# A change to a kernel

A Trainium2 kernel in Tile for eight cores. Each change is traced through the code before it is run; then its result is given, and at the end why.

## The inputs

From the reference program:

~~~python
D_MODEL = 1024
BATCH = 1
SEQ = 1024
DEPTH = 1
HEAD_DIM = 64
N_Q_HEADS = 8
N_KV_HEADS = 2
GROUP = N_Q_HEADS // N_KV_HEADS
WINDOW = 128
BLOCK = 128
ATTN_WIDTH = N_Q_HEADS * HEAD_DIM
KV_WIDTH = N_KV_HEADS * HEAD_DIM
CONV_WIDTH_CH = 512
CONV_TAPS = 3
MIX_WIDTH = ATTN_WIDTH + CONV_WIDTH_CH
IN_WIDTH = ATTN_WIDTH + 2 * KV_WIDTH + 3 * CONV_WIDTH_CH
D_FF = 2816
EPS = 1e-6
NEG_INF = -1e30
kernel_name = "hybrid_swa_sink_shortconv_convffn"
_drawn_inputs = setup_float32
def setup_float32(seed: int = 0) -> dict:
    key = jax.random.key(0)
    ks = jax.random.split(key, 16)
    f = jnp.float32
    L = DEPTH
    def gain(k, n):
        return jnp.ones((L, n), f) + 0.05 * jax.random.normal(k, (L, n), f)
    return {
        "x": jax.random.normal(ks[0], (BATCH, SEQ, D_MODEL), f),
        "attn_norm_w": gain(ks[1], D_MODEL),
        "w_in": jax.random.normal(ks[2], (L, D_MODEL, IN_WIDTH), f) * D_MODEL ** -0.5,
        "q_norm_w": gain(ks[3], HEAD_DIM),
        "k_norm_w": gain(ks[4], HEAD_DIM),
        "sinks": 0.5 * jax.random.normal(ks[5], (L, N_Q_HEADS), f),
        "conv_mix_w": jax.random.normal(ks[6], (L, CONV_TAPS, CONV_WIDTH_CH), f) * CONV_TAPS ** -0.5,
        "attn_out_norm_w": gain(ks[7], ATTN_WIDTH),
        "conv_out_norm_w": gain(ks[8], CONV_WIDTH_CH),
        "w_out": jax.random.normal(ks[9], (L, MIX_WIDTH, D_MODEL), f) * MIX_WIDTH ** -0.5,
        "ffn_norm_w": gain(ks[10], D_MODEL),
        "w_up": jax.random.normal(ks[11], (L, D_MODEL, 2 * D_FF), f) * D_MODEL ** -0.5,
        "ffn_conv_w": jax.random.normal(ks[12], (L, CONV_TAPS, 2 * D_FF), f) * CONV_TAPS ** -0.5,
        "w_down": jax.random.normal(ks[13], (L, D_FF, D_MODEL), f) * D_FF ** -0.5,
    }
def setup_float32(seed=0):
    import zlib
    import numpy as np
    out = dict(_drawn_inputs(seed))
    spreads = {}
    factors = {'sinks': 8.0}
    for name, (base, spread) in spreads.items():
        noise = np.random.default_rng([zlib.crc32(name.encode()), seed]).standard_normal(out[name].shape)
        drawn = base * np.exp(spread * noise) if base else spread * noise
        out[name] = __import__('jax').numpy.asarray(drawn.astype(out[name].dtype))
    for name, factor in factors.items():
        out[name] = (out[name] * factor).astype(out[name].dtype)
    return out
def setup_inputs():
    return {k: jnp.asarray(v).astype(jnp.bfloat16) for k, v in setup_float32(0).items()}
~~~

## The kernel

This version passes the check below.

~~~python
from contextlib import ExitStack
import ml_dtypes
import numpy as np
from concourse import bass, mybir
from concourse.libnrt import (
    PhysicalAddress,
    get_dma_mask_from_physical,
    logical_to_physical_core_id,
)
BF = mybir.dt.bfloat16
F32 = mybir.dt.float32
ALU = mybir.AluOpType
ACTF = mybir.ActivationFunctionType
AX = mybir.AxisListType
ET = mybir.EngineType
EPS = 1e-6
NEG = -1e30
C_MASK, C_IDP, C_COL = 128, 384, 512
def input_shard_spec():
    return {"w_down": (None, "hbm", None)}
def _tables():
    q = np.arange(128)[:, None]
    k = np.arange(256)[None, :]
    rel = q + 128 - k
    band = (rel >= 0) & (rel < 128)
    tab = np.zeros((8, 128, 514), np.float32)
    tab[:, :, 0:128] = np.eye(128)
    for r in range(8):
        tab[r, :, C_MASK:C_IDP] = np.where(band & ((k >= 128) | (r > 0)), 0.0, NEG)
        tab[r, :, C_IDP:C_COL] = np.eye(128) * (r > 0)
        tab[r, :, C_COL] = r % 2
        tab[r, :, C_COL + 1] = 1 - r % 2
    return tab.astype(ml_dtypes.bfloat16)
def _peer(arm, rank):
    base = arm.logical - arm.logical % 8
    phys = logical_to_physical_core_id(base + rank, 0, trn_type="TRN2")
    pa = PhysicalAddress.from_phys(phys)
    return pa, get_dma_mask_from_physical(arm.pa.phys, phys)
def kernel(tc, ins, outs):
    nc = tc.nc
    out = outs[0][0]
    x_d = ins["x"][0]
    win_d = ins["w_in"][0].rearrange("(kt p) f -> p kt f", p=128)
    wup_d = ins["w_up"][0].rearrange("(kt p) f -> p kt f", p=128)
    wdn_d = ins["w_down"][0].rearrange("(j p) f -> p j f", p=128)
    wout_d = ins["w_out"][0].rearrange("(k p) f -> p k f", p=128)
    tab_d = nc.inline_tensor(_tables(), name="const_tab")
    sp_pid = nc.sync.partition_id()
    gp_pid = nc.gpsimd.partition_id()
    dv_pid = nc.vector.partition_id()
    ac_pid = nc.scalar.partition_id()
    sp_h, gp_h = sp_pid % 2, gp_pid % 2
    with ExitStack() as es:
        sb = es.enter_context(tc.sbuf_pool(name="sb", bufs=1))
        wk = es.enter_context(tc.sbuf_pool(name="wk", bufs=2))
        jk = es.enter_context(tc.sbuf_pool(name="jk", bufs=1))
        fw = es.enter_context(tc.sbuf_pool(name="fw", bufs=3))
        pone = es.enter_context(tc.psum_pool(name="pone", bufs=8))
        T = lambda shape, dt, name: sb.tile(shape, dt, name=name)
        bank = lambda shape, dt, name: pone.tile(shape, dt, name=name, tag="one")
        hal = T([128, 8, 2], BF, "hal")
        h2m = T([128, 8, 130], BF, "h2m")
        dr = T([128, 2, 512], BF, "dr")
        gath = T([128, 8, 1024], BF, "gath")
        ctab = T([128, 514], BF, "ctab")
        ident = ctab[:, 0:128]
        mask = ctab[:, C_MASK:C_IDP]
        identp = ctab[:, C_IDP:C_COL]
        colt = T([128, 2], F32, "colt")
        ones = T([128, 128], BF, "ones")
        sinkb = T([128, 8], F32, "sinkb")
        nsink = T([128, 8], F32, "nsink")
        prmA = T([8, 128], BF, "prmA")
        prmB = T([22, 128], BF, "prmB")
        prmC = T([74, 128], BF, "prmC")
        gA = T([128, 8], F32, "gA")
        gM = T([128, 22], F32, "gM")
        gB = gM[:, 2:22]
        gC = T([128, 74], F32, "gC")
        gqk = T([128, 1], F32, "gqk")
        eps = T([128, 1], F32, "eps")
        eps64 = T([128, 1], F32, "eps64")
        dgw = T([128, 12, 128], BF, "dgw")
        ind = T([128, 2], BF, "ind")
        rq8 = T([128, 8], F32, "rq8")
        sqT = T([128, 4, 128], BF, "sqT")
        warm = T([128, 512], BF, "warm")
        x = [T([128, 1024], BF, f"x{t}") for t in range(2)]
        hT = T([128, 8, 130], BF, "hT")
        hP = T([128, 8, 128], BF, "hP")
        kbd = T([128, 2, 2, 256], BF, "kbd")
        vv = T([128, 2, 2, 65], BF, "vv")
        qT = T([128, 4, 128], BF, "qT")
        P = T([128, 8, 256], BF, "P")
        PT = T([128, 8, 2, 128], BF, "PT")
        a = T([128, 8, 64], BF, "a")
        aT = T([128, 4, 128], BF, "aT")
        c_ = T([128, 4, 128], BF, "c_")
        zz = T([128, 4, 130], BF, "zz")
        bgs = T([128, 4, 128], BF, "bgs")
        sqc = T([128, 4, 128], BF, "sqc")
        cw = T([128, 4, 128], BF, "cw")
        x1 = T([128, 1024], BF, "x1")
        h2o = T([128, 8, 130], BF, "h2o")
        hsend = T([128, 8, 2], BF, "hsend")
        act = T([128, 11, 2, 128], BF, "act")
        dsend = T([128, 2, 512], BF, "dsend")
        xr = T([128, 1024], F32, "xr")
        wkv = T([128, 8, 256], BF, "wkv")
        wq = T([128, 8, 512], BF, "wq")
        wcv = [T([128, 8, 3, 256], BF, f"wcv{i}") for i in range(2)]
        wo = T([128, 8, 1024], BF, "wo")
        wup = [T([128, 8, 1408], BF, f"wup{i}") for i in range(2)]
        wdn = T([128, 11, 1024], BF, "wdn")
        nc.vector.memset(warm[:], 0.0)
        nc.vector.memset(hal[:], 0.0)
        nc.vector.memset(eps[:], EPS)
        nc.vector.memset(eps64[:], 64 * EPS)
        nc.vector.memset(ind[:], 0.0)
        nc.vector.memset(ind[0:64, 0:1], 1.0)
        nc.vector.memset(ind[64:128, 1:2], 1.0)
        nc.vector.memset(h2o[:, :, 0:2], 0.0)
        nc.vector.memset(ones[:], 1.0)
        nc.vector.memset(kbd[:], 0.0)
        nc.vector.memset(vv[:, :, :, 64:65], 1.0)
        nc.scalar.preload_act_table_set("natural_log_exp_and_others")
        paced = []
        def load(out_, in_, depth=3):
            d = nc.sync.dma_start(out=out_, in_=in_)
            if len(paced) >= depth:
                tc.add_manual_dep(
                    d.ins,
                    paced[-depth].ins.name,
                    mybir.DependencyInfo(mybir.DependencyClass.Sync, mybir.DependencyReason.DATA),
                    reason="bounded load backlog",
                )
            paced.append(d)
        gload = lambda out_, in_: nc.gpsimd.dma_start(out=out_, in_=in_)
        nc.scalar.dma_start(out=ctab[:], in_=tab_d[bass.ds(ac_pid, 1), :, :].rearrange("a p f -> (a p) f"))
        nc.sync.dma_start(out=x[0][:], in_=x_d[bass.ds(sp_pid * 128, 128), :])
        nc.sync.dma_start(out=x[1][:], in_=x_d[bass.ds((sp_pid + 7) % 8 * 128, 128), :])
        rows = lambda ap: ap.rearrange("(k p) -> k p", p=128)
        gload(prmA[0:8, :], rows(ins["attn_norm_w"][0]))
        for i, nm in ((0, "q_norm_w"), (1, "k_norm_w")):
            gload(
                prmB[i : i + 1, :].rearrange("o (r d) -> o r d", r=2),
                ins[nm][0:1, :].unsqueeze(1).to_broadcast([1, 2, 64]),
            )
        gload(sinkb[:], ins["sinks"][0].partition_broadcast(128))
        gload(prmB[10:22, :], ins["conv_mix_w"][0].rearrange("t (k p) -> (t k) p", p=128))
        gload(prmB[2:6, :], rows(ins["attn_out_norm_w"][0]))
        gload(prmB[6:10, :], rows(ins["conv_out_norm_w"][0]))
        gload(prmC[0:8, :], rows(ins["ffn_norm_w"][0]))
        for i in range(2):
            for t3 in range(3):
                r0 = 8 + i * 33 + t3 * 11
                gload(prmC[r0 : r0 + 11, :], rows(ins["ffn_conv_w"][0, t3, bass.ds(gp_h * 1408 + i * 2816, 1408)]))
        load(wkv[:], win_d[:, :, 512:768])
        for i in range(2):
            load(wq[:, :, i * 256 : i * 256 + 256], win_d[:, :, i * 256 : i * 256 + 256])
        for i in range(2):
            for n, c0 in enumerate((1280, 1792, 768)):
                load(wcv[i][:, :, n, :], win_d[:, :, c0 + i * 256 : c0 + i * 256 + 256])
        for i in range(4):
            load(wo[:, i * 2 : i * 2 + 2, :], wout_d[:, i * 2 : i * 2 + 2, :])
        def load_up(j0):
            nj = min(2, 11 - j0)
            for i in range(2):
                load(
                    wup[i][:, :, j0 * 128 : (j0 + nj) * 128],
                    wup_d[:, :, bass.ds(sp_h * 1408 + (i * 2816 + j0 * 128), nj * 128)],
                    depth=2,
                )
        for j0 in range(0, 4, 2):
            load_up(j0)
        def rsqrt(dst, src, scale, bias=eps):
            nc.scalar.activation(dst, src, ACTF.Ln, scale=scale, bias=bias[:])
            nc.scalar.activation(dst, dst, ACTF.Exp, scale=-0.5)
        def diag(scale, name, base=ident):
            d = wk.tile([128, 128], BF, name=name)
            nc.scalar.activation(d[:], base, ACTF.Copy, scale=scale)
            return d
        def T_mm(xt, dg):
            pd = bank([128, 4, 128], F32, "psTd")
            pe = bank([128, 1, 128], F32, "psTe")
            pa = bank([128, 3, 128], F32, "psTa")
            for k in range(8):
                ps, i = (pd, k) if k < 4 else (pa, k - 4) if k < 7 else (pe, 0)
                nc.tensor.matmul(ps[:, i, :], lhsT=xt[:, k * 128 : k * 128 + 128], rhs=dg, start=True, stop=True)
            return pd, pe, pa
        def T_out(banks, gain, dstT, tok0, tail="both"):
            pd, pe, pa = banks
            ts = slice(tok0, tok0 + 128)
            wide = lambda ps, k0, k1: nc.vector.tensor_tensor(
                dstT[:, k0:k1, ts], ps[:], gain[:, k0:k1].unsqueeze(2).to_broadcast([128, k1 - k0, 128]), ALU.mult
            )
            wide(pd, 0, 4)
            if tail != "late":
                for k in range(4, 7):
                    nc.scalar.activation(dstT[:, k, ts], pa[:, k - 4, :], ACTF.Copy, scale=gain[:, k : k + 1])
            if tail == "late":
                wide(pa, 4, 7)
            if tail in ("act", "late"):
                nc.scalar.activation(dstT[:, 7, ts], pe[:, 0, :], ACTF.Copy, scale=gain[:, 7:8])
            else:
                nc.vector.tensor_scalar(dstT[:, 7, ts], pe[:, 0, :], gain[:, 7:8], None, ALU.mult)
        sss = {}
        def x_sq(t):
            ss = sss[t] = T([128, 1], F32, f"ss_{t}")
            if t == 0:
                sd = wk.tile([128, 1], F32, name="sd")
                junk = jk.tile([128, 512], BF, name="junkd")
                junka = jk.tile([128, 1024], BF, name="junka")
                nc.scalar.activation(junka[:, 0:512], x[0][:, 0:512], ACTF.Square, accum_out=ss[:])
                half = x[0][:, 512:1024]
                nc.vector.tensor_tensor_reduce(junk[:], half, half, 1.0, 0.0, ALU.mult, ALU.add, sd[:])
                nc.vector.tensor_tensor(ss[:], ss[:], sd[:], ALU.add)
            else:
                junka = jk.tile([128, 1024], BF, name="junka")
                nc.scalar.activation(junka[:], x[1][:], ACTF.Square, accum_out=ss[:])
            rsqrt(ss[:], ss[:], 1.0 / 1024)
        def halo():
            d2 = wk.tile([128, 2], BF, name="d2")
            nc.vector.tensor_scalar(d2[:], identp[:, 126:128], sss[1][:], None, ALU.mult)
            ps = bank([128, 8, 2], F32, "psH")
            for k in range(8):
                nc.tensor.matmul(ps[:, k, :], lhsT=x[1][:, k * 128 : k * 128 + 128], rhs=d2[:], start=True, stop=True)
            nc.vector.tensor_tensor(hT[:, :, 0:2], ps[:], gA[:].unsqueeze(2).to_broadcast([128, 8, 2]), ALU.mult)
        kvp, sqk = {}, {}
        rk = T([128, 2, 2], F32, "rk")
        def kv_mm(b):
            ps = kvp[b] = bank([128, 2, 2, 64], F32, "pskv")
            for k in range(8):
                nc.tensor.matmul(
                    ps[:].rearrange("p a g d -> p (a g d)"),
                    lhsT=hT[:, k, 2:130] if b else hP[:, k, :],
                    rhs=wkv[:, k, :],
                    start=(k == 0),
                    stop=(k == 7),
                )
        def k_sq(b):
            sq = wk.tile([128, 2, 64], F32, name="sqk")
            nc.scalar.activation(sq[:], kvp[b][:, 0], ACTF.Square, scale=1.0 if b else sss[1][:])
            nc.vector.tensor_reduce(rk[:, b, :], sq[:], AX.X, ALU.add)
        def v_out(b):
            nc.scalar.activation(vv[:, b, :, 0:64], kvp[b][:, 1], ACTF.Copy, scale=1.0 if b else sss[1][:])
        kn = T([128, 2, 2, 2, 64], BF, "kn")
        def k_norm(b):
            if b == 0:
                nc.vector.tensor_scalar(rk[:, 0, :], rk[:, 0, :], sss[1][:], None, ALU.mult)
            nc.vector.tensor_tensor(
                kn[:, b],
                kvp[b][:, 0].unsqueeze(2).to_broadcast([128, 2, 2, 64]),
                rk[:, b, :].unsqueeze(2).unsqueeze(3).to_broadcast([128, 2, 2, 64]),
                ALU.mult,
            )
        def k_T():
            pks = [bank([128, 2, 128], BF, "pk") for _ in range(4)]
            for b in (1, 0):
                for g in range(2):
                    for i in range(2):
                        nc.tensor.transpose(pks[2 * g + i][:, b, :], kn[:, b, g].rearrange("p c d -> p (c d)"), ident)
            for g in range(2):
                for i in range(2):
                    pp = slice(i * 64, i * 64 + 64)
                    src = pks[2 * g + i][pp].rearrange("p b r -> p (b r)")
                    if i == 0:
                        nc.vector.tensor_scalar(kbd[pp, g, i, :], src, gqk[pp, :], None, ALU.mult)
                    else:
                        nc.scalar.activation(kbd[pp, g, i, :], src, ACTF.Copy, scale=gqk[pp, :])
        qps = {}
        def q_mm(h):
            ps = qps[h] = bank([128, 2, 128], F32, "psq")
            for i in range(2):
                hp = 2 * h + i
                for k in range(8):
                    nc.tensor.matmul(
                        ps[:, i, :], lhsT=wq[:, k, hp * 128 : hp * 128 + 128], rhs=hT[:, k, 2:130], start=(k == 0), stop=(k == 7)
                    )
        def q_out(h):
            nc.scalar.activation(qT[:, 2 * h : 2 * h + 2, :], qps[h][:], ACTF.Copy)
        def q_sq(h):
            nc.scalar.activation(sqT[:, 2 * h : 2 * h + 2, :], qps[h][:], ACTF.Square)
        def q_norm():
            ps = bank([128, 4, 2], F32, "psr")
            for hp in range(4):
                nc.tensor.matmul(ps[:, hp, :], lhsT=sqT[:, hp, :], rhs=ind[:], start=True, stop=True)
            rsqrt(rq8[:], ps[:].rearrange("p a b -> p (a b)"), 1.0, eps64)
        m8 = T([128, 8], F32, "m8")
        nm = T([128, 8], F32, "nm")
        rl = T([128, 8], F32, "rl")
        Ss = {}
        def att_S(hp):
            S = Ss[hp] = bank([128, 2, 256], F32, "S")
            nc.tensor.matmul(S[:], lhsT=qT[:, hp, :], rhs=kbd[:, hp // 2], start=True, stop=False)
            nc.tensor.matmul(S[:], lhsT=ident, rhs=mask.unsqueeze(1).to_broadcast([128, 2, 256]), start=False, stop=True)
        def att_max(hp):
            hs = slice(2 * hp, 2 * hp + 2)
            nc.vector.tensor_reduce(m8[:, hs], Ss[hp][:], AX.X, ALU.max)
        def att_nm1(hp):
            hs = slice(2 * hp, 2 * hp + 2)
            nc.vector.scalar_tensor_tensor(nm[:, hs], m8[:, hs], -1.0, rq8[:, hs], ALU.mult, ALU.mult)
        def att_nm2(hp):
            hs = slice(2 * hp, 2 * hp + 2)
            nc.vector.tensor_tensor(nm[:, hs], nm[:, hs], nsink[:, hs], ALU.min)
        def att_exp(hp):
            for i in range(2):
                hd = 2 * hp + i
                hc = slice(hd, hd + 1)
                nc.scalar.activation(P[:, hd, :], Ss[hp][:, i, :], ACTF.Exp, bias=nm[:, hc], scale=rq8[:, hc])
        def att_P(hp):
            hs = slice(2 * hp, 2 * hp + 2)
            pP = bank([128, 2, 2, 128], BF, "pP")
            for i in range(2):
                for b in range(2):
                    nc.tensor.transpose(pP[:, i, b, :], P[:, 2 * hp + i, b * 128 : b * 128 + 128], ident)
            nc.vector.tensor_copy(PT[:, hs], pP[:])
        e8 = T([128, 8], F32, "e8")
        def att_den():
            nc.vector.tensor_tensor(e8[:], sinkb[:], nm[:], ALU.add)
            nc.scalar.activation(e8[:], e8[:], ACTF.Exp)
        rA = T([128, 1], F32, "rA")
        rC = T([128, 1], F32, "rC")
        def att_O():
            O = [bank([128, 4, 65], F32, "O") for _ in range(2)]
            for hd in range(8):
                for b in range(2):
                    nc.tensor.matmul(
                        O[hd // 4][:, hd % 4, :], lhsT=PT[:, hd, b, :], rhs=vv[:, b, hd // 4, :], start=(b == 0), stop=(b == 1)
                    )
            hs = [slice(4 * g, 4 * g + 4) for g in range(2)]
            for g in range(2):
                nc.vector.tensor_tensor(rl[:, hs[g]], O[g][:, :, 64], e8[:, hs[g]], ALU.add)
            nc.vector.reciprocal(rl[:], rl[:])
            for g in range(2):
                nc.vector.tensor_tensor(
                    a[:, hs[g], :], O[g][:, :, 0:64], rl[:, hs[g]].unsqueeze(2).to_broadcast([128, 4, 64]), ALU.mult
                )
        def att_r():
            junk = jk.tile([128, 512], BF, name="junk")
            nc.scalar.activation(junk[:], a[:].rearrange("p a d -> p (a d)"), ACTF.Square, accum_out=rA[:])
            rsqrt(rA[:], rA[:], 1.0 / 512)
        def att_T():
            pa = bank([128, 4, 128], BF, "pa")
            for i in range(4):
                nc.tensor.transpose(pa[:, i, :], a[:, 2 * i : 2 * i + 2, :].rearrange("p a d -> p (a d)"), ident)
            nc.vector.tensor_tensor(aT[:], pa[:], gB[:, 0:4].unsqueeze(2).to_broadcast([128, 4, 128]), ALU.mult)
        cps = {}
        def conv_in(h, n):
            lo = 2 if n == 2 else 0
            ps = cps[h, n] = bank([128, 2, 130 - lo], F32, "psc")
            for c in range(2):
                for k in range(8):
                    nc.tensor.matmul(
                        ps[:, c, :],
                        lhsT=wcv[h][:, k, n, c * 128 : c * 128 + 128],
                        rhs=hT[:, k, lo:130],
                        start=(k == 0),
                        stop=(k == 7),
                    )
        def conv_zc(h, on_act):
            hs = slice(2 * h, 2 * h + 2)
            if on_act:
                nc.scalar.activation(zz[:, hs, :], cps[h, 0][:], ACTF.Copy)
            else:
                nc.vector.tensor_copy(zz[:, hs, :], cps[h, 0][:])
        def conv_zm(h):
            hs = slice(2 * h, 2 * h + 2)
            nc.vector.tensor_tensor(zz[:, hs, :], zz[:, hs, :], cps[h, 1][:], ALU.mult)
        def conv_bg(h):
            nc.scalar.activation(bgs[:, 2 * h : 2 * h + 2, :], cps[h, 2][:], ACTF.Copy)
        def conv_taps(h):
            ps = cps[h, 3] = bank([128, 2, 128], F32, "psy")
            for c in range(2):
                ct = 2 * h + c
                for tap in range(3):
                    nc.tensor.matmul(
                        ps[:, c, :], lhsT=dgw[:, tap * 4 + ct, :], rhs=zz[:, ct, tap : tap + 128], start=(tap == 0), stop=(tap == 2)
                    )
        def conv_out(h):
            hs = slice(2 * h, 2 * h + 2)
            nc.vector.tensor_tensor(c_[:, hs, :], cps[h, 3][:], bgs[:, hs, :], ALU.mult)
            nc.gpsimd.tensor_tensor(sqc[:, hs, :], c_[:, hs, :], c_[:, hs, :], ALU.mult)
            nc.scalar.activation(cw[:, 2 * h, :], c_[:, 2 * h, :], ACTF.Copy, scale=gB[:, 4 + 2 * h : 5 + 2 * h])
            nc.vector.tensor_scalar(cw[:, 2 * h + 1, :], c_[:, 2 * h + 1, :], gB[:, 5 + 2 * h : 6 + 2 * h], None, ALU.mult)
        def conv_norm():
            psn = bank([128, 1], F32, "psn")
            for ct in range(4):
                nc.tensor.matmul(psn[:], lhsT=sqc[:, ct, :], rhs=ones[:, 0:1], start=(ct == 0), stop=(ct == 3))
            rsqrt(rC[:], psn[:], 1.0 / 512)
        def proj(src, w0, po, ks):
            if not po:
                po += [bank([128, 512], F32, "psW") for _ in range(2)]
            for n in range(2):
                for i in ks:
                    nc.tensor.matmul(
                        po[n][:], lhsT=src[:, i, :], rhs=wo[:, w0 + i, n * 512 : n * 512 + 512], start=(i == 0), stop=(i == 3)
                    )
        def stage_xa(po):
            for n in range(2):
                ns = slice(n * 512, n * 512 + 512)
                nc.vector.scalar_tensor_tensor(xr[:, ns], po[n][:], rA[:], x[0][:, ns], ALU.mult, ALU.add)
        def stage_x1(po):
            ss3 = wk.tile([128, 4], F32, name="ss3")
            for m, (n, lo, w) in enumerate(((0, 0, 512), (1, 0, 256), (1, 256, 256))):
                ns = slice(n * 512 + lo, n * 512 + lo + w)
                nc.vector.scalar_tensor_tensor(x1[:, ns], po[n][:, lo : lo + w], rC[:], xr[:, ns], ALU.mult, ALU.add)
                junk = jk.tile([128, 512], BF, name="junk")
                nc.scalar.activation(junk[:, 0:w], x1[:, ns], ACTF.Square, accum_out=ss3[:, m : m + 1])
            c = 1.0 / 1024
            nc.vector.tensor_scalar(ss3[:, 3:4], ss3[:, 0:1], c, EPS, ALU.mult, ALU.add)
            nc.vector.scalar_tensor_tensor(ss3[:, 3:4], ss3[:, 1:2], c, ss3[:, 3:4], ALU.mult, ALU.add)
            ss = wk.tile([128, 1], F32, name="ss")
            rsqrt(ss[:], ss3[:, 2:3], c, ss3[:, 3:4])
            return diag(ss[:], "dg")
        shared = [b[:] for b in (hal, h2m, dr, gath)]
        cc = es.enter_context(tc.collective(replica_groups=[list(range(8))], shared_outs=shared, sems=8))
        s_hal, s_h2, s_d0, s_d1, *sems_f = cc.sems
        def stage_exchange():
            nc.vector.tensor_copy(hsend[:], h2o[:, :, 128:130])
            for arm in tc.SwitchCoreId([ET.Pool], n=128):
                me = arm.logical % 8
                pa, mask_ = _peer(arm, me ^ 1)
                cc.remote_dma(h2m[:], h2o[:], remote_sem=s_h2, pid=pa.pnc, routing_id=pa.rid, dma_engine_mask=mask_)
                for to in (me + 1, me + 2):
                    if me % 2 and to < 8:
                        pa, mask_ = _peer(arm, to)
                        cc.remote_dma(hal[:], hsend[:], remote_sem=s_hal, pid=pa.pnc, routing_id=pa.rid, dma_engine_mask=mask_)
                if me >= 2:
                    src = logical_to_physical_core_id(arm.logical - 1 - me % 2, 0, trn_type="TRN2")
                    cc.wait_inc(s_hal, bin(get_dma_mask_from_physical(src, arm.pa.phys)).count("1"), acquire=[hal[:]])
            cc.wait_inc(s_h2, 16, acquire=[h2m[:]])
            odd, even = colt[:, 0:1], colt[:, 1:2]
            hb = wk.tile([128, 8, 2], F32, name="hb")
            ha = wk.tile([128, 8, 2], F32, name="ha")
            nc.vector.tensor_scalar(hb[:], hsend[:], even, None, ALU.mult)
            arrived = nc.vector.tensor_scalar(ha[:], h2m[:, :, 128:130], odd, None, ALU.mult)
            nc.vector.scalar_tensor_tensor(h2o[:, :, 0:2], hal[:], even, ha[:], ALU.mult, ALU.add)
            nc.vector.scalar_tensor_tensor(h2m[:, :, 0:2], hal[:], odd, hb[:], ALU.mult, ALU.add)
            paced.append(arrived)
            for j0 in range(4, 11, 2):
                load_up(j0)
            for j0 in range(0, 11, 3):
                nj = min(3, 11 - j0)
                load(wdn[:, j0 : j0 + nj, :], wdn_d[:, j0 : j0 + nj, :], depth=2)
        def gw(i, tap, j):
            c = 8 + i * 33 + tap * 11 + j
            return gC[:, c : c + 1]
        pend = []
        pus = {}
        def up_mm(j, i, g, lo, hi):
            src = h2m if g else h2o
            for k in range(8):
                nc.tensor.matmul(
                    pus[j][i][:, g, lo:hi],
                    lhsT=wup[i][:, k, j * 128 : j * 128 + 128],
                    rhs=src[:, k, lo:hi],
                    start=(k == 0),
                    stop=(k == 7),
                )
        def up_early(j):
            pus[j] = [bank([128, 2, 130], F32, "psu") for _ in range(2)]
            for i in range(2):
                up_mm(j, i, 0, 2, 130)
        def stage_up(j):
            early = j in pus
            if not early:
                pus[j] = [bank([128, 2, 130], F32, "psu") for _ in range(2)]
            pu = pus[j]
            for i in range(2):
                up_mm(j, i, 1, 0, 130)
                up_mm(j, i, 0, 0, 2 if early else 130)
            tap = lambda i, t3: pu[i][:, :, t3 : t3 + 128]
            tg = fw.tile([128, 2, 2, 128], F32, name="tg")
            t1 = fw.tile([128, 2, 128], F32, name="t1")
            nc.scalar.activation(tg[:, 0], tap(0, 2), ACTF.Copy, scale=gw(0, 2, j))
            for t3 in (1, 0):
                nc.vector.scalar_tensor_tensor(tg[:, 0], tap(0, t3), gw(0, t3, j), tg[:, 0], ALU.mult, ALU.add)
            nc.scalar.activation(t1[:], tap(1, 1), ACTF.Copy, scale=gw(1, 1, j))
            nc.scalar.activation(tg[:, 1], tap(1, 2), ACTF.Copy, scale=gw(1, 2, j))
            nc.vector.scalar_tensor_tensor(t1[:], tap(1, 0), gw(1, 0, j), t1[:], ALU.mult, ALU.add)
            finish_up()
            pend.append((j, tg, t1))
        def finish_up(eng=nc.gpsimd):
            if pend:
                j, tg, t1 = pend.pop()
                sg = fw.tile([128, 2, 128], F32, name="sg")
                nc.scalar.activation(sg[:], tg[:, 0], ACTF.Silu)
                eng.tensor_tensor(t1[:], t1[:], tg[:, 1], ALU.add)
                eng.tensor_tensor(act[:, j], sg[:], t1[:], ALU.mult)
        def down_mm(ps, g, c0, n):
            for j in range(11):
                nc.tensor.matmul(ps, lhsT=act[:, j, g, :], rhs=wdn[:, j, c0 : c0 + n], start=(j == 0), stop=(j == 10))
        chunks = tuple((c, 256) for c in range(0, 1024, 256))
        def stage_down():
            xrv = xr[:].rearrange("p (n c) -> p n c", n=2)
            def partial(n):
                ps = bank([128, 512], F32, "psP")
                down_mm(ps[:], 1, n * 512, 512)
                if n:
                    nc.scalar.activation(dsend[:, 1, :], ps[:], ACTF.Copy)
                else:
                    nc.vector.tensor_copy(dsend[:, 0, :], ps[:])
            def own(c0, n):
                if c0 % 512 == 0:
                    hf = c0 // 512
                    nc.vector.tensor_tensor(xrv[:, hf], x1[:, c0 : c0 + 512], dr[:, hf, :], ALU.add)
                ps = bank([128, 512], F32, "psO")
                down_mm(ps[:, 0:n], 0, c0, n)
                nc.vector.tensor_tensor(gath[:, 0, c0 : c0 + n], ps[:, 0:n], xr[:, c0 : c0 + n], ALU.add)
            partial(0)
            partial(1)
            for arm in tc.SwitchCoreId([ET.Pool], n=128):
                pa, mask_ = _peer(arm, arm.logical % 8 ^ 1)
                for n, sem in enumerate((s_d0, s_d1)):
                    cc.remote_dma(
                        dr[:, n, :], dsend[:, n, :], remote_sem=sem, pid=pa.pnc, routing_id=pa.rid, dma_engine_mask=mask_
                    )
            for n, sem in enumerate((s_d0, s_d1)):
                cc.wait_inc(sem, 16, acquire=[dr[:, n, :]])
            for c0, n in chunks:
                own(c0, n)
            for arm in tc.SwitchCoreId([ET.Pool], n=128):
                me = arm.logical % 8
                if me:
                    pa, mask_ = _peer(arm, 0)
                    for (c0, n), sem in zip(chunks, sems_f):
                        cc.remote_dma(
                            gath[:, me, c0 : c0 + n],
                            gath[:, 0, c0 : c0 + n],
                            remote_sem=sem,
                            pid=pa.pnc,
                            routing_id=pa.rid,
                            dma_engine_mask=mask_,
                        )
                else:
                    for (c0, n), sem in zip(chunks, sems_f):
                        inc = 0
                        for r in range(1, 8):
                            src = logical_to_physical_core_id(arm.logical + r, 0, trn_type="TRN2")
                            inc += bin(get_dma_mask_from_physical(src, arm.pa.phys)).count("1")
                        cc.wait_inc(sem, inc, acquire=[gath[:, :, c0 : c0 + n]])
            ov = out.rearrange("(r p) c -> p r c", p=128)
            for arm in tc.SwitchCoreId([ET.SP], n=128):
                if arm.logical % 8 == 0:
                    for c0, n in chunks:
                        nc.sync.dma_start(out=ov[:, :, c0 : c0 + n], in_=gath[:, :, c0 : c0 + n])
        es.enter_context(tc.manual_schedule(engines={ET.PE, ET.Pool, ET.DVE, ET.Activation}))
        def keep_warm(n):
            pw = bank([128, 512], F32, "pw")
            for _ in range(n):
                nc.tensor.matmul(pw[:], lhsT=warm[:, 0:128], rhs=warm[:], start=True, stop=True)
        keep_warm(10)
        x_sq(0)
        dg0 = diag(sss[0][:], "dg")
        pT1 = T_mm(x[1], ident)
        pA = bank([128, 8], BF, "pA")
        nc.tensor.transpose(pA[:], prmA[:], ident[0:8, 0:8])
        nc.vector.tensor_copy(gA[:], pA[:])
        T_out(pT1, gA, hP, 0, "late")
        pT0 = T_mm(x[0], dg0[:])
        T_out(pT0, gA, hT, 2)
        nc.vector.tensor_copy(colt[:], ctab[:, C_COL : C_COL + 2])
        x_sq(1)
        kv_mm(0)
        kv_mm(1)
        k_sq(1)
        k_sq(0)
        q_mm(0)
        rsqrt(rk[:].rearrange("p a b -> p (a b)"), rk[:].rearrange("p a b -> p (a b)"), 1.0 / 64)
        halo()
        q_out(0)
        q_sq(0)
        pB = bank([128, 22], BF, "pB")
        nc.tensor.transpose(pB[:], prmB[:], ident[0:22, 0:22])
        q_mm(1)
        nc.vector.tensor_copy(gM[:], pB[:])
        k_norm(1)
        nc.vector.tensor_tensor(gqk[:], gM[:, 0:1], gM[:, 1:2], ALU.mult)
        k_norm(0)
        nc.vector.tensor_scalar(nsink[:], sinkb[:], -1.0, None, ALU.mult)
        nc.gpsimd.tensor_tensor(
            dgw[:],
            ident.unsqueeze(1).to_broadcast([128, 12, 128]),
            gB[:, 8:20].unsqueeze(2).to_broadcast([128, 12, 128]),
            ALU.mult,
        )
        q_out(1)
        k_T()
        q_sq(1)
        conv_in(0, 0)
        conv_zc(0, False)
        q_norm()
        v_out(1)
        v_out(0)
        for hp in range(4):
            att_S(hp)
        att_max(0)
        att_nm1(0)
        att_max(1)
        att_nm2(0)
        att_nm1(1)
        att_max(2)
        att_nm2(1)
        att_nm1(2)
        att_max(3)
        att_nm2(2)
        att_nm1(3)
        att_nm2(3)
        for hp in range(4):
            att_exp(hp)
        att_den()
        conv_in(0, 1)
        conv_zm(0)
        att_P(0)
        conv_in(0, 2)
        conv_bg(0)
        att_P(1)
        conv_in(1, 0)
        conv_zc(1, True)
        att_P(2)
        att_P(3)
        conv_taps(0)
        conv_out(0)
        conv_in(1, 1)
        att_O()
        att_r()
        conv_zm(1)
        conv_in(1, 2)
        conv_bg(1)
        att_T()
        conv_taps(1)
        conv_out(1)
        po_c, po_a = [], []
        proj(aT, 0, po_a, range(4))
        proj(cw, 4, po_c, (0, 1))
        stage_xa(po_a)
        conv_norm()
        proj(cw, 4, po_c, (2, 3))
        pC = bank([128, 74], BF, "pC")
        nc.tensor.transpose(pC[:], prmC[:], ident[0:74, 0:74])
        nc.scalar.activation(gC[:], pC[:], ACTF.Copy)
        keep_warm(8)
        dg = stage_x1(po_c)
        T_out(T_mm(x1, dg[:]), gC[:, 0:8], h2o, 2)
        nc.scalar.preload_act_table_set("silu_and_others")
        up_early(0)
        up_early(1)
        stage_exchange()
        for j in range(11):
            stage_up(j)
        finish_up(nc.vector)
        stage_down()
~~~

## The check

Each version is built for the chip and then run in the instruction-level simulator with its race detector on. The run must end, and the outputs must be finite and agree with the reference within bounds. A version can fail by a data race, a semaphore race, a deadlock, NaN or inf, wrong values, a read of memory that it has not written, or a refusal by the build. The simulator fills memory that was never written with NaN and refuses most reads of bytes that still belong to an earlier tile. Tile gives a tile its slot at its first write; tiles of one tag take their slots in the order in which the code first writes them, while other ready work may be reordered; a deadlock over slots is found when the kernel is built.

## Change 1, to the kernel above

~~~diff
--- before.py
+++ after.py
@@ -69,7 +69,6 @@
         colt = T([128, 2], F32, "colt")
         ones = T([128, 128], BF, "ones")
         sinkb = T([128, 8], F32, "sinkb")
-        nsink = T([128, 8], F32, "nsink")
         prmA = T([8, 128], BF, "prmA")
         prmB = T([22, 128], BF, "prmB")
         prmC = T([74, 128], BF, "prmC")
@@ -161,7 +160,7 @@
         for i in range(2):
             for n, c0 in enumerate((1280, 1792, 768)):
                 load(wcv[i][:, :, n, :], win_d[:, :, c0 + i * 256 : c0 + i * 256 + 256])
-        for i in range(4):
+        for i in (2, 0, 1, 3):
             load(wo[:, i * 2 : i * 2 + 2, :], wout_d[:, i * 2 : i * 2 + 2, :])
         def load_up(j0):
             nj = min(2, 11 - j0)
@@ -205,19 +204,17 @@
             else:
                 nc.vector.tensor_scalar(dstT[:, 7, ts], pe[:, 0, :], gain[:, 7:8], None, ALU.mult)
         sss = {}
+        Pf = P[:].rearrange("p a b -> p (a b)")
         def x_sq(t):
             ss = sss[t] = T([128, 1], F32, f"ss_{t}")
             if t == 0:
                 sd = wk.tile([128, 1], F32, name="sd")
-                junk = jk.tile([128, 512], BF, name="junkd")
-                junka = jk.tile([128, 1024], BF, name="junka")
-                nc.scalar.activation(junka[:, 0:512], x[0][:, 0:512], ACTF.Square, accum_out=ss[:])
+                nc.scalar.activation(Pf[:, 0:512], x[0][:, 0:512], ACTF.Square, accum_out=ss[:])
                 half = x[0][:, 512:1024]
-                nc.vector.tensor_tensor_reduce(junk[:], half, half, 1.0, 0.0, ALU.mult, ALU.add, sd[:])
+                nc.vector.tensor_tensor_reduce(Pf[:, 512:1024], half, half, 1.0, 0.0, ALU.mult, ALU.add, sd[:])
                 nc.vector.tensor_tensor(ss[:], ss[:], sd[:], ALU.add)
             else:
-                junka = jk.tile([128, 1024], BF, name="junka")
-                nc.scalar.activation(junka[:], x[1][:], ACTF.Square, accum_out=ss[:])
+                nc.scalar.activation(Pf[:, 1024:2048], x[1][:], ACTF.Square, accum_out=ss[:])
             rsqrt(ss[:], ss[:], 1.0 / 1024)
         def halo():
             d2 = wk.tile([128, 2], BF, name="d2")
@@ -289,25 +286,25 @@
         m8 = T([128, 8], F32, "m8")
         nm = T([128, 8], F32, "nm")
         rl = T([128, 8], F32, "rl")
-        Ss = {}
+        Ss, Sms = {}, {}
         def att_S(hp):
             S = Ss[hp] = bank([128, 2, 256], F32, "S")
-            nc.tensor.matmul(S[:], lhsT=qT[:, hp, :], rhs=kbd[:, hp // 2], start=True, stop=False)
-            nc.tensor.matmul(S[:], lhsT=ident, rhs=mask.unsqueeze(1).to_broadcast([128, 2, 256]), start=False, stop=True)
+            nc.tensor.matmul(S[:], lhsT=qT[:, hp, :], rhs=kbd[:, hp // 2], start=True, stop=True)
         def att_max(hp):
+            Sm = Sms[hp] = wk.tile([128, 2, 256], F32, name="Sm")
+            for i in range(2):
+                hd = 2 * hp + i
+                hc = slice(hd, hd + 1)
+                nc.vector.tensor_tensor_reduce(
+                    Sm[:, i, :], Ss[hp][:, i, :], mask, rq8[:, hc], sinkb[:, hc], ALU.add, ALU.max, m8[:, hc]
+                )
+        def att_nm(hp):
             hs = slice(2 * hp, 2 * hp + 2)
-            nc.vector.tensor_reduce(m8[:, hs], Ss[hp][:], AX.X, ALU.max)
-        def att_nm1(hp):
-            hs = slice(2 * hp, 2 * hp + 2)
-            nc.vector.scalar_tensor_tensor(nm[:, hs], m8[:, hs], -1.0, rq8[:, hs], ALU.mult, ALU.mult)
-        def att_nm2(hp):
-            hs = slice(2 * hp, 2 * hp + 2)
-            nc.vector.tensor_tensor(nm[:, hs], nm[:, hs], nsink[:, hs], ALU.min)
+            nc.vector.tensor_scalar(nm[:, hs], m8[:, hs], -1.0, None, ALU.mult)
         def att_exp(hp):
             for i in range(2):
                 hd = 2 * hp + i
-                hc = slice(hd, hd + 1)
-                nc.scalar.activation(P[:, hd, :], Ss[hp][:, i, :], ACTF.Exp, bias=nm[:, hc], scale=rq8[:, hc])
+                nc.scalar.activation(P[:, hd, :], Sms[hp][:, i, :], ACTF.Exp, bias=nm[:, hd : hd + 1])
         def att_P(hp):
             hs = slice(2 * hp, 2 * hp + 2)
             pP = bank([128, 2, 2, 128], BF, "pP")
@@ -462,14 +459,21 @@
             pus[j] = [bank([128, 2, 130], F32, "psu") for _ in range(2)]
             for i in range(2):
                 up_mm(j, i, 0, 2, 130)
+        def up_late(js):
+            for j in js:
+                for i in range(2):
+                    up_mm(j, i, 1, 2, 130)
+            for j in js:
+                for i in range(2):
+                    for g in range(2):
+                        up_mm(j, i, g, 0, 2)
         def stage_up(j):
-            early = j in pus
-            if not early:
+            if j not in pus:
                 pus[j] = [bank([128, 2, 130], F32, "psu") for _ in range(2)]
+                for i in range(2):
+                    for g in range(2):
+                        up_mm(j, i, g, 0, 130)
             pu = pus[j]
-            for i in range(2):
-                up_mm(j, i, 1, 0, 130)
-                up_mm(j, i, 0, 0, 2 if early else 130)
             tap = lambda i, t3: pu[i][:, :, t3 : t3 + 128]
             tg = fw.tile([128, 2, 2, 128], F32, name="tg")
             t1 = fw.tile([128, 2, 128], F32, name="t1")
@@ -578,7 +582,6 @@
         k_norm(1)
         nc.vector.tensor_tensor(gqk[:], gM[:, 0:1], gM[:, 1:2], ALU.mult)
         k_norm(0)
-        nc.vector.tensor_scalar(nsink[:], sinkb[:], -1.0, None, ALU.mult)
         nc.gpsimd.tensor_tensor(
             dgw[:],
             ident.unsqueeze(1).to_broadcast([128, 12, 128]),
@@ -595,32 +598,23 @@
         v_out(0)
         for hp in range(4):
             att_S(hp)
-        att_max(0)
-        att_nm1(0)
-        att_max(1)
-        att_nm2(0)
-        att_nm1(1)
-        att_max(2)
-        att_nm2(1)
-        att_nm1(2)
-        att_max(3)
-        att_nm2(2)
-        att_nm1(3)
-        att_nm2(3)
+        for hp in range(4):
+            att_max(hp)
+            att_nm(hp)
         for hp in range(4):
             att_exp(hp)
         att_den()
         conv_in(0, 1)
         conv_zm(0)
-        att_P(0)
         conv_in(0, 2)
         conv_bg(0)
-        att_P(1)
+        att_P(0)
         conv_in(1, 0)
         conv_zc(1, True)
+        att_P(1)
         att_P(2)
+        conv_taps(0)
         att_P(3)
-        conv_taps(0)
         conv_out(0)
         conv_in(1, 1)
         att_O()
@@ -628,12 +622,12 @@
         conv_zm(1)
         conv_in(1, 2)
         conv_bg(1)
+        po_c, po_a = [], []
+        proj(cw, 4, po_c, (0, 1))
         att_T()
         conv_taps(1)
         conv_out(1)
-        po_c, po_a = [], []
         proj(aT, 0, po_a, range(4))
-        proj(cw, 4, po_c, (0, 1))
         stage_xa(po_a)
         conv_norm()
         proj(cw, 4, po_c, (2, 3))
@@ -647,6 +641,7 @@
         up_early(0)
         up_early(1)
         stage_exchange()
+        up_late((0, 1))
         for j in range(11):
             stage_up(j)
         finish_up(nc.vector)
~~~

### Trace

1. Hunks in order.
 - `nsink` tile dropped.
 - `wo` loads reordered to (2, 0, 1, 3).
 - `x_sq`: scratch tiles `junkd` and `junka` dropped, and a flat view `Pf` of `P` used instead.
 - Attention: the mask matmul is dropped. New `Sm` tile `[128, 2, 256]` F32 in `wk` (bufs=2). `tensor_tensor_reduce` takes mask, `rq8` and `sinkb`. `att_nm` replaces nm1/nm2, and `att_exp` reads `Sm`.
 - `up_late` added, and `stage_up` runs matmuls only for j not in `pus`.
 - The `nsink` computation is removed.
 - Loop order: `att_max`/`att_nm` per hp, `att_P` and `conv_taps(0)` moved, `proj(cw, 4, po_c, (0, 1))` moved before `att_T`.
 - `up_late((0, 1))` called after `stage_exchange()`.

2. `wo` order. i=2 fills rows 4:6, which `proj(cw, 4, po_c, (0, 1))` reads as `wo[:, w0 + i]` with w0=4. All four pieces still load under the same names, and `paced` only chains them to loads issued before. No fault.

3. `Pf`. `P` is `[128, 8, 256]` BF, 2048 elements flat. Square writes 0:512, the VectorE reduce writes 512:1024, and `x_sq(1)` writes 1024:2048, so the three ranges are disjoint. Later `att_exp` overwrites all of `P` before `att_P` reads it. Do any of the old bytes survive to a reader? The eight `P[:, hd, :]` writes of 256 cover 2048, so none do. Tile orders the overwrites by tile history.

4. New reduce. `in0` is `Ss` in PSUM and `mask` is in SBUF, which keeps within the rule of the Trainium skill's PSUM page that a VectorE instruction may take one tensor input from PSUM. `rq8[:, hc]` and `sinkb[:, hc]` are `[128, 1]` F32, so the two pointer scalars share a dtype as the scalar-operand page requires. All operands start at partition 0. Whether the builder takes an AP in the `scale` slot is not shown, since the passing use gives 1.0 and 0.0.

5. Its values. By the argument order of the old use, `Sm = (S + mask) * rq8`, and m8 is the max from seed `sinkb`. Old: nm = min(-m·rq8, -sink). New: nm = -max(sink, m·rq8). These are equal, as rq8 is positive. `att_exp` uses bias nm without scale, matching the pre-scaled `Sm`. Masked entries are about -1e30 times rq8, finite, and Exp gives 0. `att_den` still reads `sinkb` plus `nm`. Values hold.

6. `Sm` slots: four tiles on two slots. `att_max(2)` on VectorE waits for the release of `Sm` 0, which is the end of `att_exp(0)` on ScalarE. Does `att_exp(0)` wait on anything behind `att_max(2)`? It needs `Sm` 0 and nm 0:2, both written by `att_max(0)`/`att_nm(0)`, earlier in VectorE order. Ahead of it on ScalarE stand `q_sq(1)`, the `q_norm` rsqrt and `v_out`, none needing `att_max(2)`. `att_max(3)` waits likewise on `att_exp(1)`. No cycle.

7. PSUM slots, tag "one", 8 banks. The `S` banks are released by `att_max`, sooner than before. After them come psc(0,1), psc(0,2), pP0, psc(1,0), pP1, pP2, psy0, pP3. The readers of each precede on VectorE/ScalarE whatever needs the later bank: pP3's copy stands before `conv_out(0)`, and `att_P(3)` on PE needs only P and a bank, with psy0 alone held past it. Near `po_a`: psc(1,1), O×2, psc(1,2), po_c×2, pa, psy1 is eight. The ninth needs any one of these banks released, for example psc(1,1), read by `conv_zm(1)`, which depends on earlier PE work. It drains.

8. `proj(cw, ..., (0, 1))` moved up: `cw` 0 and 1 come from `conv_out(0)`, traced before. Its group stays open in its own two banks until `(2, 3)`, so no other start flag touches them.

9. `up_late`. For j=0 and 1, `up_early` wrote g=0 columns 2:130; `up_late` adds g=1 2:130, then 0:2 for both g. All 2×130 columns are written before `tap` reads 0:130. Each k loop is closed before the next starts in that bank, so a later start clears bits but no data still to be accumulated. `h2m` 2:130 is read after `cc.wait_inc(s_h2, 16, acquire=[h2m[:]])`, and 0:2 after the VectorE writes in `stage_exchange`. For j=2 and j=10, `not in pus` runs the full 0:130 for both g. Covered.

10. Space in bytes per partition. The weights `wkv` 4096, `wq` 8192, `wcv` 24576, `wo` 16384, `wup` 45056, `wdn` 22528 give 120832. The rest of `sb`, each tile rounded up to 32: through `ident`'s `ctab` 21600; with constants, `prm*`, gains, `dgw`, `sqT`, `warm` 28416; with `x`, `hT`, `hP`, `kbd`, `vv`, `qT`, `P`, `PT` 48448; with `a`, `aT`, `c_`, `zz`, `bgs`, `sqc`, `cw`, `h2o`, `hsend` 57760, as `x1` has the name of `x[1]` and shares its slot; with `act`, `dsend`, `xr` 69536; with `ss_*`, `rk`, `kn`, `m8`, `nm`, `rl`, `e8`, `rA`, `rC` 70848. So `sb` is 191680.

11. Other pools: `fw` 3×(2048+1024+1024) = 12288. `jk` now holds only `junk`, 1024. `wk` is 2×(sd 32, dg 256, d2 32, sqk 512, ss3 32, ss 32, hb 64, ha 64) = 2048, plus `Sm` 2×2048 = 4096, so 6144. Total 191680 + 12288 + 1024 + 6144 = 211136.

12. Limit: the SBUF page of the Trainium skill gives 224 KiB active less 16 KiB of descriptor scratch, about 208 KiB, that is 212992. The new total is within about 1,700 bytes of it. Check against the passing kernel: add `nsink` 32, `junkd` 1024, `junka` 2048 and remove `Sm` 4096, giving 210144, under by about 2,700. The change grows by 992.

13. Weighing. Dataflow, PSUM slots, accumulation groups and values all close. The one finding is space: the P aliasing recovers 3072 bytes and `nsink` 32, but `Sm` needs 4096. This would be met at build, before anything runs. The limit is stated as approximate, so a fit by a narrow margin stays possible. The forecast is a refusal for lack of SBUF.

Verdict before the run: the build refuses it (chance of passing: 42 in 100).

### Result

The version passed the check.

## Why change 1 passed

A near version was refused by the build:

~~~text
ValueError: Not enough space for pool "fw" with 12 kb per partition, max_allocated=0 in MemoryType.SB. There was 6.65625 kb per partition left
Pool allocated at kernel.py:71
~~~

From that version to this one (the hunks that bear on the fault; one other is left out):

~~~diff
--- before.py
+++ after.py
@@ -92,5 +92,4 @@
         qT = T([128, 4, 128], BF, "qT")
         P = T([128, 8, 256], BF, "P")
-        Sm = T([128, 8, 256], F32, "Sm")
         PT = T([128, 8, 2, 128], BF, "PT")
         a = T([128, 8, 64], BF, "a")
@@ -206,17 +205,15 @@
                 nc.vector.tensor_scalar(dstT[:, 7, ts], pe[:, 0, :], gain[:, 7:8], None, ALU.mult)
         sss = {}
+        Pf = P[:].rearrange("p a b -> p (a b)")
         def x_sq(t):
             ss = sss[t] = T([128, 1], F32, f"ss_{t}")
             if t == 0:
                 sd = wk.tile([128, 1], F32, name="sd")
-                junk = jk.tile([128, 512], BF, name="junkd")
-                junka = jk.tile([128, 1024], BF, name="junka")
-                nc.scalar.activation(junka[:, 0:512], x[0][:, 0:512], ACTF.Square, accum_out=ss[:])
+                nc.scalar.activation(Pf[:, 0:512], x[0][:, 0:512], ACTF.Square, accum_out=ss[:])
                 half = x[0][:, 512:1024]
-                nc.vector.tensor_tensor_reduce(junk[:], half, half, 1.0, 0.0, ALU.mult, ALU.add, sd[:])
+                nc.vector.tensor_tensor_reduce(Pf[:, 512:1024], half, half, 1.0, 0.0, ALU.mult, ALU.add, sd[:])
                 nc.vector.tensor_tensor(ss[:], ss[:], sd[:], ALU.add)
             else:
-                junka = jk.tile([128, 1024], BF, name="junka")
-                nc.scalar.activation(junka[:], x[1][:], ACTF.Square, accum_out=ss[:])
+                nc.scalar.activation(Pf[:, 1024:2048], x[1][:], ACTF.Square, accum_out=ss[:])
             rsqrt(ss[:], ss[:], 1.0 / 1024)
         def halo():
@@ -290,14 +287,15 @@
         nm = T([128, 8], F32, "nm")
         rl = T([128, 8], F32, "rl")
-        Ss = {}
+        Ss, Sms = {}, {}
         def att_S(hp):
             S = Ss[hp] = bank([128, 2, 256], F32, "S")
             nc.tensor.matmul(S[:], lhsT=qT[:, hp, :], rhs=kbd[:, hp // 2], start=True, stop=True)
         def att_max(hp):
+            Sm = Sms[hp] = wk.tile([128, 2, 256], F32, name="Sm")
             for i in range(2):
                 hd = 2 * hp + i
                 hc = slice(hd, hd + 1)
                 nc.vector.tensor_tensor_reduce(
-                    Sm[:, hd, :], Ss[hp][:, i, :], mask, rq8[:, hc], sinkb[:, hc], ALU.add, ALU.max, m8[:, hc]
+                    Sm[:, i, :], Ss[hp][:, i, :], mask, rq8[:, hc], sinkb[:, hc], ALU.add, ALU.max, m8[:, hc]
                 )
         def att_nm(hp):
~~~

The tightest place is SBUF, and the deciding rule is the builder's space check in the message. The near version had 6.65625 KiB, 6816 bytes, left when `fw` asked for 12 KiB, 12288: short by 5472.

Two edits free the room. `Sm = T([128, 8, 256], F32, "Sm")` took 8192 bytes; `wk.tile([128, 2, 256], F32, name="Sm")` on two slots takes 4096, a gain of 4096. Writing the squares to `Pf` removes `junkd` (1024) and `junka` (2048), a gain of 3072. Together 7168, so 13984 bytes are left for 12288, with 1696 spare. Neither edit alone covers 5472. All these sizes are multiples of 32, so padding does not affect the result.

The saving brings two new orderings. `Pf`'s three ranges are disjoint, and `att_exp` rewrites all eight rows of `P` before `att_P` reads them. `att_max(2)` reuses the slot of `Sms[0]` after `att_exp(0)`, whose inputs come only from `att_max(0)` and `att_nm(0)`, earlier in VectorE order. No slot cycle arises. The race-checked run ended cleanly; nothing was run on a chip.

The trace in hindsight. Step 13 went wrong: the new total of 211136 is under about 212,800, so the count gives no ground for a refusal. The tile sums in steps 10 and 11 recount correctly to 211136, since `x[1]` and the later `x1` have one name in `sb` and share one slot of 2048. By the same padded count the near version used 206016 bytes before `fw`, and the message leaves 6816, so the builder offered 212832, which is 160 less than the page's figure. The message and the page thus differ by only 160 bytes, so the page's approximation is not what made the count overrun.

The printed code could show the tile sizes, and that `x[1]` and `x1` share a name. Step 4's open question about pointer operands in the `tensor_tensor_reduce` scale slot is answered by the pass: the builder accepts `rq8[:, hc]`. Steps 6, 7 and 9 reach the right conclusion.

To carry over. When a change moves scratch between SBUF pools, count the bytes it adds and frees times the `bufs` slots of each tag; count tiles of one tag in one pool once, at the largest, as `x[1]` and `x1` here.
